# A change to a kernel

A Trainium2 kernel in raw Bass. Each change is traced through the code before it is run; then its result is given, and at the end why.

## The inputs

From the reference program:

~~~python
D_MODEL = 1024
BATCH = 1
SEQ = 256
DEPTH = 2
BRANCH_WIDTH = 512
N_BRANCHES = 3
SWA_Q_HEADS = 8
SWA_KV_HEADS = 2
SWA_GROUP = SWA_Q_HEADS // SWA_KV_HEADS
SWA_HEAD_DIM = BRANCH_WIDTH // SWA_Q_HEADS
WINDOW = 128
N_BUCKETS = 32
MAX_DISTANCE = 128
CONV_CHANNELS = BRANCH_WIDTH
CONV_WIDTH = 31
MLA_HEADS = 8
MLA_Q_RANK = 256
MLA_KV_RANK = 128
MLA_NOPE_DIM = 64
MLA_ROPE_DIM = 32
MLA_V_DIM = BRANCH_WIDTH // MLA_HEADS
ROPE_THETA = 10000.0
Q_BLOCK = 128
D_FF = 4 * D_MODEL
EPS = 1e-6
NEG_INF = -1e30
IN_SPLIT_SIZES = (
    SWA_Q_HEADS * SWA_HEAD_DIM,
    SWA_KV_HEADS * SWA_HEAD_DIM,
    SWA_KV_HEADS * SWA_HEAD_DIM,
    2 * CONV_CHANNELS,
    MLA_Q_RANK,
    MLA_KV_RANK,
    MLA_ROPE_DIM,
    N_BRANCHES * D_MODEL,
)
IN_COLS = sum(IN_SPLIT_SIZES)
IN_SPLIT_POINTS = tuple(sum(IN_SPLIT_SIZES[: i + 1]) for i in range(len(IN_SPLIT_SIZES) - 1))
DEPTH_2 = 1
GRID_W = 64
CTX_LEN = 256
H_RET = 4
RET_DK = 128
RET_DV = 128
RET_W = H_RET * RET_DV
def setup_inputs(seed=0):
    out = dict(first_inputs(seed))
    for name, value in second_inputs(seed + 1).items():
        if name != "x":
            out[name + "_2"] = value
    return out
def setup_inputs(seed=0):
    import zlib
    import numpy as np
    out = dict(_drawn_inputs(seed))
    spreads = {}
    factors = {'swa_sinks': 5.902,
     'g_q_norm': 4.025,
     'g_kv_norm': 3.303,
     'b_conv_ln': 3.579,
     'norm_mix_post_2': 4.203,
     'norm_ffn_post_2': 6.246,
     'gdn_a_log_2': 2.812,
     'ret_gn_w_2': 4.008,
     'gdn_norm_w_2': 4.677}
    for name, (base, spread) in spreads.items():
        noise = np.random.default_rng([zlib.crc32(name.encode()), seed]).standard_normal(out[name].shape)
        drawn = base * np.exp(spread * noise) if base else spread * noise
        out[name] = jnp.asarray(drawn.astype(out[name].dtype))
    for name, factor in factors.items():
        out[name] = (out[name] * factor).astype(out[name].dtype)
    return out
~~~

## The kernel

This version passes the check below. Parts that the changes do not touch are left out, as marked.

~~~python
from contextlib import ExitStack
import numpy as np
import concourse.bass as bass
import concourse.mybir as mybir
ALU = mybir.AluOpType
ACT = mybir.ActivationFunctionType
AX = mybir.AxisListType
F32 = mybir.dt.float32
I32 = mybir.dt.int32
F32R = mybir.dt.float32r
P = 128
D = 1024
T = 256
KT = D // P
LAYERS = 2
# ... lines 16 to 19 left out
N_BUCKETS = 32
FF_TILES = 32
SEG = ((0, 128), (128, 384))
CHUNK = 4096
SLOTS = 4
MOD_CHUNKS = 12
LAYER_CHUNKS = 32
# ... lines 27 to 29 left out
EXPERTS = 64
# ... lines 31 to 60 left out
ORDER_OF_UNITS = unit_order()
# ... lines 62 to 83 left out
LP_COLS = _at
# ... lines 85 to 149 left out
def at(l, per_layer, n):
    return l * per_layer + n
def build(nc, stream, experts, params_once, params_layer, consts, positions, ctx_t, x_t, small, wt_rows, out):
    with ExitStack() as ctx:
        def sb(name, shape, dt=F32):
            return ctx.enter_context(nc.sbuf_tensor(name, shape, dt))
        def sem(name):
            return ctx.enter_context(nc.semaphore(name))
        ps = ctx.enter_context(nc.psum_tensor("ps", [P, 8, 512], F32))
# ... lines 159 to 163 left out
        xT = sb("xT", [P, KT, T])
# ... lines 165 to 167 left out
        lay_all = sb("lay_all", [P, LAYERS, LP_COLS])
        ones = sb("ones", [P, P])
        modT = sb("modT", [P, 48, 2])
        def carve(at_, *dims):
            n = int(np.prod(dims))
            v = arena[:, at_:at_ + n]
            if len(dims) == 1:
                return v
            names = "abc"[:len(dims)]
            return v.rearrange(f"p ({' '.join(names)}) -> p {' '.join(names)}", **dict(zip(names, dims)))
# ... lines 178 to 197 left out
        sq_in = carve(26112, KT, T)
        ARENA_AT = SLOTS * CHUNK
        slot_raw = [placed(f"slot_{n}", CHUNK * n, [CHUNK], F32) for n in range(SLOTS)]
# ... lines 201 to 203 left out
        hm_lo = placed("h_mlp_rest", ARENA_AT + 23552, [KT, T])
        ff_hi = placed("ff_rounded", ARENA_AT, [FF_TILES, T])
# ... lines 206 to 211 stand in the diff
        bias = sb("bias", [P, HEADS, 384])
        rope_at = -(-nc.sbuf_base // 32) * 32
# ... lines 214 to 223 left out
        esum = sb("esum", [P, 3, 4])
# ... lines 225 to 235 left out
        def V_(name, k):
            return vec[:, VP[name] + k:VP[name] + k + 1]
# ... lines 238 to 243 stand in the diff
        free = [sem(f"bank_free_{b}") for b in range(2)]
        v_chain = sem("vector_step")
        a_chain = sem("scalar_step")
        s_ones = sem("ones_set")
# ... lines 248 to 251 left out
        s_x = sem("x_loaded")
        s_reach = sem("bias_masks_ready")
        s_bf = sem("bias_tiles_full")
        s_bc = sem("bias_tiles_copied")
# ... lines 256 to 261 stand in the diff
        s_cn = sem("latents_normed")
# ... lines 263 to 309 left out
        def wait_chunk(pe, l, c):
            pe.wait_ge(landed[c % SLOTS], at(l, 16 * LAYER_CHUNKS // SLOTS, 16 * (c // SLOTS + 1)))
        NCHUNK = MOD_CHUNKS + LAYERS * LAYER_CHUNKS + MIX_CHUNKS
        LAYER_AT = MOD_CHUNKS
        MIX_AT = MOD_CHUNKS + LAYERS * LAYER_CHUNKS
        MOD_FIRST = 4
        RK, RV, GK, GV, RQ, GQ, MIX_REST = (MIX_AT + c for c in range(7))
        ORDER = [LAYER_AT + c for c in range(LAYERS * LAYER_CHUNKS)]
        ORDER += [c for c in range(MOD_FIRST)] + [RK, 4, RQ, GK, 5, GQ, 6, GV, 7, RV, 8, 9, 10, 11]
        ORDER += [c for c in range(MIX_REST, NCHUNK)]
        assert sorted(ORDER) == list(range(NCHUNK))
# ... lines 321 to 340 left out
        def store_bias(sp):
            sp.wait_ge(s_bc, 6)
            rows = bias_rows.rearrange("(q g) h k -> q (g h) k", g=QG)
            for j in range(QG):
                for i in range(6):
                    src = bias_tile(i)[N_BUCKETS * j:N_BUCKETS * (j + 1), :]
                    if i < 2:
                        q0 = 4 * (QG * i + j)
                        dst = rows[q0:q0 + 4, :, 0:128].rearrange("q g k -> g q k")
                        sp.dma_start(dst, src.rearrange("p (q k) -> p q k", q=4)).then_inc(s_bs, 16)
                    else:
                        q0 = 2 * (QG * (i - 2) + j)
                        dst = rows[q0:q0 + 2, :, 128:384].rearrange("q g k -> g q k")
                        sp.dma_start(dst, src.rearrange("p (q k) -> p q k", q=2)).then_inc(s_bs, 16)
        def load_bias(sp):
            sp.wait_ge(s_bs, 16 * 6 * QG)
            sp.dma_start(bias[:, :, :], bias_rows).then_inc(s_bl, 16)
# ... lines 358 to 372 left out
        ctxT = bias[:, :, :].rearrange("p h k -> p (h k)")[:, 0:KT * T].rearrange("p (k t) -> p k t", k=KT)
        sq_x = carve(23552, KT, T)
# ... lines 375 to 380 stand in the diff
        buf = [[carve(12036 + 3072 * d + 512 * n, RH, C) for n in range(6)] for d in range(2)]
# ... lines 382 to 441 left out
        part = [work[0:EXPERTS, 620 + n:621 + n] for n in range(4)]
# ... lines 443 to 480 left out
        STEPS = [(q, s) for q in range(2) for s in range(2)]
# ... lines 482 to 488 stand in the diff
        F2 += ["gcol", "rkv100", "rkv101", "oret2", "oret3"]
        for q, s in STEPS:
            for d in range(2):
                F2 += [f"Gr{q}{s}{d}"]
            for d in range(2):
                F2 += [f"KK{q}{s}{d}", f"Br{q}{s}{d}"]
            if q:
                F2 += [f"KQ{q}{s}{d}" for d in range(2)]
            i = STEPS.index((q, s))
            F2 += [f"early{3 * i}"] if i else ["early0", "early1"]
            for n in range(4):
                F2 += [f"U{n}_{q}{s}{d}" for d in range(2)]
                if n == 0:
                    F2 += [f"early{3 * i + 1}"] if i else []
                    continue
                F2 += [f"W{w}{n}_{q}{s}{d}" for w in range(2) for d in range(2)]
                for d in range(2):
                    F2 += ([f"XU{n}_{q}{s}{d}"] if n < 3 else []) + [f"UX{n}_{q}{s}{d}"]
            F2 += [f"w{q}{s}{d}" for d in range(2)] + [f"v{q}{s}{d}" for d in range(2)]
            if q:
                F2 += [f"Gq{q}{s}{d}" for d in range(2)] + [f"o{q}{s}{d}" for d in range(2)]
            F2 += [f"S{q}{s}{d}" for d in range(2)] + [f"early{3 * i + 2}"]
        F2 += [f"ga{i}" for i in range(2, 6)] + ["ryT0", "ryT1", "gyT0", "gyT1", "ga6", "ga7"]
        F2 += [f"wr{i}" for i in range(4)] + [f"wg{i}" for i in range(4)] + [f"wo{i}" for i in range(4)] + ["mnorm", "fnorm"]
        F2_AT = {name: n for n, name in enumerate(F2)}
        assert len(F2_AT) == len(F2)
# ... lines 515 to 521 stand in the diff
            "combined", "h2_rounded", "silu_done", "gathered_copied", "hidden_copied", "y_by_scalar",
            "h2_rest", "routing", "expert_hidden_ready", "picks_ready", "gives_ready", "y_by_vector",
            "scalar_step_2", "loads2",
# ... lines 525 to 540 left out
        def in_wait(pe, n, c):
            if ENTRIES[n][1] == "main":
                main_wait(pe, n, c)
            elif c == 0:
# ... lines 545 to 560 left out
        def main_free(eng, n, c):
# ... lines 562 to 568 left out
            elif used_by == 1 or m == 0:
# ... lines 570 to 572 left out
        def E_(name):
            return events[name]
        def b2(name):
            return F2_AT[name] % 8
        def bank2(name, *dims):
            v = ps[:, b2(name), :]
            return v if not dims else v.rearrange("p (a b) -> p a b", a=dims[0])
        def room(pe, name):
            if F2_AT[name] >= 8:
                pe.wait_ge(free2[b2(name)], F2_AT[name] // 8)
        def got(eng, name):
            eng.wait_ge(full2[b2(name)], F2_AT[name] // 8 + 1)
        def read(eng, name):
            eng.sem_inc(free2[b2(name)], 1)
# ... lines 587 to 592 left out
        def second_tensor(pe):
            pend = [SLOTS - 1]
            chunk_at = [LAYERS * LAYER_CHUNKS]
            ones_m = ones[:, :]
            def mul(o, lhs, rhs, start, stop, **kw):
                mm = nc.tensor.matmul(o, lhs, rhs, start=start, stop=stop, **kw)
                if pend and start and not stop:
                    mm.then_inc(used[pend.pop()], 1)
                return mm
            def take():
                c = chunk_at[0]
                chunk_at[0] += 1
                pe.wait_ge(landed[c % SLOTS], 16 * (c // SLOTS + 1))
                return slot_raw[c % SLOTS][:, :]
# ... lines 607 to 609 left out
            def done(mm, name):
                mm.then_inc(full2[b2(name)], 1)
            def stats(name, src, nk, n, o=0):
                room(pe, name)
# ... lines 614 to 625 stand in the diff
                for k in range(KT):
                    j = k % 4
                    mm = mul(bank2(f"m{i}", 4)[32 * j:32 * j + 32], csil_w[:, k, :], w[:, k], k < 4, k >= 4)
                done(mm, f"m{i}")
                spent()
            def turn_mod(name, first):
                room(pe, name)
                for i in range(first, first + 4):
                    pe.wait_ge(E_("mod_rows"), i + 1)
                    for f in range(4):
                        o = 2 * (4 * (i - first) + f)
# ... lines 637 to 650 stand in the diff
                    room(pe, f"{nm}{t}")
                    if nm == "rk" and t == 2:
                        pe.wait_ge(E_("normed"), 2)
                    for k in range(KT):
                        if nm == "rk" and t == 0 and k % 2 == 0:
                            pe.wait_ge(E_("modulated"), k // 2 + 1)
                        mm = mul(bank2(f"{nm}{t}"), hT[:, k, t * P:(t + 1) * P], w[:, k * 512:(k + 1) * 512], k == 0, k == KT - 1)
                    done(mm, f"{nm}{t}")
            def conv_features(nm):
                w = take()
                for h in range(4):
                    room(pe, f"{nm}{h}")
                    for k in range(KT):
                        mm = mul(bank2(f"{nm}{h}"), w[:, (h * KT + k) * P:(h * KT + k + 1) * P], hT[:, k, :], k == 0, k == KT - 1)
                    done(mm, f"{nm}{h}")
                spent()
            def features(names, w, rhs, nk, o=0):
                for i, name in enumerate(names):
                    room(pe, name)
                    for j in range(2):
                        for k in range(nk):
                            a = o + ((2 * i + j) * nk + k) * P
                            mm = mul(bank2(name, 2)[:, j, :], w[:, a:a + P], rhs(k), k == 0, k == nk - 1)
                    done(mm, name)
            def unit_sums(names, src, first):
                for i, name in enumerate(names):
                    pe.wait_ge(E_("unit_squares"), first + i)
                    room(pe, name)
                    done(nc.tensor.matmul(bank2(name), ones_m, src[:, i, :, :].rearrange("p h d -> p (h d)"), start=True, stop=True), name)
            def turned(name, src):
                room(pe, name)
                for h in range(4):
                    mm = nc.tensor.transpose(bank2(name)[:, h * P:(h + 1) * P], src(h), T_("ident", P))
# ... lines 684 to 693 left out
            token_tiles("rk", take(), range(4))
            spent()
            mod_chunk(4)
# ... lines 697 to 699 left out
            mod_chunk(5)
            features(["gqA", "gqB"], take(), xh, KT)
            spent()
            mod_chunk(6)
            conv_features("gv")
            mod_chunk(7)
            room(pe, "gab")
            for t in range(4):
                for k in range(KT):
                    mm = mul(bank2("gab")[:, 16 * t:16 * t + 16], hT[:, k, t * P:(t + 1) * P], w_small[:, 16 * k:16 * k + 16], k == 0, k == KT - 1)
# ... lines 710 to 718 left out
            pe.wait_ge(E_("heads_ready"), 1)
# ... lines 720 to 724 left out
            pe.wait_ge(E_("heads_ready"), 2)
# ... lines 726 to 877 left out
            def squares_part(first):
                def part(k):
                    pe.wait_ge(E_("squares"), first + k // 2)
                    return sq_post[:, k, :]
# ... lines 882 to 887 left out
            for b in range(8):
                pe.wait_ge(free2[b], (len(F2) - b + 7) // 8)
# ... lines 890 to 892 left out
        def experts_tensor(pe):
            mm = nc.tensor.matmul
            ones_m = ones[:, :]
# ... lines 896 to 905 left out
            for t in range(2):
                for k in range(KT):
                    pe.wait_ge(E_("modulated"), 5 + k // 2)
# ... lines 909 to 983 left out
            def rows_of(i, j):
                _, _, first, width = unit_parts(ORDER_OF_UNITS[i])[j]
# ... lines 986 to 1053 left out
        def mod_row(i):
            if i < MOD_FIRST:
                return carve(24364 + 512 * i, 512)
            return (bflat[:, 2048:2560], bflat[:, 2560:3072], rope_cs[:, :, :].rearrange("p a t -> p (a t)"), T_("causal", 512))[i % 4]
        def second_scalar(act):
            link = Step(act, E_("scalar_step_2"))
            A = nc.scalar.activation
# ... lines 1061 to 1067 stand in the diff
            def copy_mod(i):
                got(act, f"m{i}")
                if i >= 2 * MOD_FIRST:
                    act.wait_ge(E_("mod_turned"), i - MOD_FIRST + 1)
# ... lines 1072 to 1086 stand in the diff
            act.wait_ge(E_("normed"), 1)
            for k in range(KT):
                z = A(hT[:, k, 0:T], hT[:, k, 0:T], ACT.Identity, bias=modT[:, k, 1:2], scale=gmix[:, 0, k:k + 1])
                if k % 2:
                    z.then_inc(E_("modulated"), 1)
            act.wait_ge(E_("loads2"), 48)
# ... lines 1093 to 1097 left out
            for t in range(4):
                got(act, f"rk{t}")
                link(A(kr[:, t, :, :].rearrange("p h d -> p (h d)"), bank2(f"rk{t}"), ACT.Copy, scale=float(C ** -0.5)))
                read(act, f"rk{t}")
            act.sem_inc(E_("copied"), 1)
            copy_mod(4)
            for t in (2, 3):
                got(act, f"rq{t}")
                link(nc.scalar.copy(qr[:, t - 2, :, :].rearrange("p h d -> p (h d)"), bank2(f"rq{t}")))
                read(act, f"rq{t}")
# ... lines 1108 to 1112 left out
            def conv_read(name, n):
                act.wait_ge(E_("conv_inputs"), n)
                read(act, name)
# ... lines 1116 to 1118 left out
            copy_mod(5)
# ... lines 1120 to 1122 left out
            copy_mod(6)
            for h in range(4):
                act.wait_ge(E_("convs"), h + 1)
                link(A(gkT[:, h, :], gkT[:, h, :], ACT.Silu))
                A(gkt[:, h, :, :].rearrange("p h d -> p (h d)"), gkT[:, h, :], ACT.Square).then_inc(E_("unit_squares"), 1)
# ... lines 1128 to 1130 left out
            for i in range(2):
                act.wait_ge(E_("convs"), 2 * i + 6)
                link(A(gqT[:, 2 * i:2 * i + 2, :], gqT[:, 2 * i:2 * i + 2, :], ACT.Silu))
                A(gvt[:, i, :, :].rearrange("p (a h) d -> p a (h d)", a=2), gqT[:, 2 * i:2 * i + 2, :], ACT.Square).then_inc(E_("unit_squares"), 1)
            copy_mod(7)
            got(act, "gab")
            link(nc.scalar.copy(ab, ps[:, b2("gab"), 0:64].rearrange("p (t c) -> p t c", t=4)))
            read(act, "gab")
            act.sem_inc(E_("copied"), 1)
            def copy_values(t):
                got(act, f"rv{t}")
                link(nc.scalar.copy(vr[:, t, :, :].rearrange("p h d -> p (h d)"), bank2(f"rv{t}")))
                read(act, f"rv{t}")
# ... lines 1144 to 1264 left out
            for i in range(4):
                got(act, f"wo{i}")
                A(sq_post[:, 2 * i:2 * i + 2, :], bank2(f"wo{i}", 2), ACT.Square, scale=0.5).then_inc(E_("squares"), 1)
            act.wait_ge(E_("mean_squares"), 12)
            A(stat3[:, 0:T], stat3[:, 0:T], ACT.Sqrt).then_inc(E_("roots"), 1)
            for i in range(4):
                act.wait_ge(E_("x_steps"), i + 5)
                A(sq_post[:, 2 * i:2 * i + 2, :], xT[:, 2 * i:2 * i + 2, :], ACT.Square).then_inc(E_("squares"), 1)
            act.wait_ge(E_("mean_squares"), 13)
            A(stat3[:, T:2 * T], stat3[:, T:2 * T], ACT.Sqrt).then_inc(E_("roots"), 1)
            for i in range(4):
# ... lines 1276 to 1278 left out
                z.then_inc(E_("modulated"), 1)
            experts_scalar(act, link)
        def experts_scalar(act, link):
# ... lines 1282 to 1317 left out
            A(token_of[:, 6:7], ones[:, 0:1], ACT.Sqrt)
            act.wait_ge(E_("combined"), UNITS)
            for t in range(2):
                for half in range(2):
                    z = A(xg[1].rearrange("p k s -> p (k s)")[:, 1024 * t + 512 * half:1024 * t + 512 * half + 512], ps[:, 4 + 2 * t + half, :], ACT.Square,
                          accum_out=y_sum[:, 2 * t + half:2 * t + half + 1])
            z.then_inc(E_("squares"), 1)
# ... lines 1325 to 1327 left out
            for half in range(2):
                A(y_norm[:, 0, 512 * half:512 * half + 512], ps[:, 4 + half, :], ACT.Identity, scale=y_scale[:, 0:1]).then_inc(E_("y_by_scalar"), 1)
# ... lines 1330 to 1332 left out
        def sync_tail(sp):
            for s in range(SLOTS):
                sp.wait_ge(used[s], NCHUNK // SLOTS + 1)
            def load(row, n, c):
                at_ = main_at_ring(n, c)
                place = main_place[at_][:, :]
                if c == 2:
                    return sp.dma_start(place, row[:, CHUNK:]).then_inc(main_landed[at_], 16)
                half = row[:, 0:CHUNK].rearrange("p (m h n) -> p h m n", m=4, h=2)[:, c]
                return sp.dma_start(place.rearrange("p (m n) -> p m n", m=4), half).then_inc(main_landed[at_], 16)
            for c in range(3):
                load(experts[EXPERTS], 0, c)
            sp.wait_ge(E_("routing"), 4)
            for n, c in PIECES[3:]:
                r = ENTRIES[n][2]
                e = sp.value_load(rank_expert[0:1, r:r + 1], min_val=0, max_val=EXPERTS - 1)
                main_free(sp, n, c)
                load(experts[bass.ds(e, 1), :, :].rearrange("a p n -> (a p) n"), n, c)
            for half in range(2):
                sp.wait_ge(E_("x_out"), half + 1)
                sp.dma_start(out[:, 4 * half:4 * half + 4, :], xT[:, 4 * half:4 * half + 4, :]).then_inc(s_out, 16)
            sp.wait_ge(s_out, 32)
# ... lines 1355 to 1373 left out
        def second_vector(dve):
            link = Step(dve, E_("vector_step_2"))
            tt, ts, stt = nc.vector.tensor_tensor, nc.vector.tensor_scalar, nc.vector.scalar_tensor_tensor
# ... lines 1377 to 1382 stand in the diff
            nc.vector.reciprocal(stat2[:, 0:T], stat2[:, 0:T]).then_inc(E_("mean_squares"), 1)
            dve.wait_ge(E_("roots"), 1)
            for k in range(KT):
# ... lines 1386 to 1391 stand in the diff
                for n in range(2):
                    z = tt(modT[:, first:last, n], bank2(name)[:, 0:2 * (last - first)].rearrange("p (f n) -> p f n", n=2)[:, :, n],
                           b_mod[:, first:last], ALU.add)
                link(z)
                read(dve, name)
                for n in scales:
                    link(ts(modT[:, 8 * n:8 * n + 8, :], modT[:, 8 * n:8 * n + 8, :], 1.0, None, ALU.add))
            for name, o, n in (("cnorm", T, 2), ("xnorm", 0, 3)):
# ... lines 1400 to 1402 left out
                read(dve, name)
                nc.vector.reciprocal(st, st).then_inc(E_("mean_squares"), 1)
                dve.wait_ge(E_("roots"), n)
                dve.wait_ge(E_("loads2"), 16) if o else dve.wait_ge(E_("x_steps"), 4)
                link(tt(hT[:, :, T - o:2 * T - o], ctxT if o else xT[:, :, :], heads_row(st, KT), ALU.mult))
            add_mod("mt0", 0, 4 * MOD_FIRST, (1,))
# ... lines 1409 to 1421 left out
            def conv3(dst, src, tap):
                w = [vec[:, cw + 3 * tap + i:cw + 3 * tap + i + 1] for i in range(3)]
                link(ts(dst, src(0), w[0], None, ALU.mult))
                link(stt(dst, src(1), w[1], dst, ALU.mult, ALU.add))
                link(stt(dst, src(2), w[2], dst, ALU.mult, ALU.add))
                dve.sem_inc(E_("convs"), 1)
            dve.wait_ge(E_("loads2"), 48)
# ... lines 1429 to 1441 left out
            dve.sem_inc(E_("heads_ready"), 1)
# ... lines 1443 to 1488 left out
            dve.sem_inc(E_("heads_ready"), 1)
# ... lines 1490 to 1705 left out
            for i in range(4):
                got(dve, f"wo{i}")
                dve.wait_ge(E_("squares"), i + 10)
# ... lines 1709 to 1717 left out
            for i in range(4):
                pair2 = slice(2 * i, 2 * i + 2)
                link(tt(mo[:, pair2, :], mo[:, pair2, :], heads_row(stat3[:, 0:T], 2), ALU.mult))
                tt(xT[:, pair2, :], xT[:, pair2, :], mo[:, pair2, :], ALU.add).then_inc(E_("x_steps"), 1)
# ... lines 1722 to 1726 left out
            for i in range(4):
                pair2 = slice(2 * i, 2 * i + 2)
                tt(h2T[:, pair2, :], xT[:, pair2, :], heads_row(stat3[:, T:2 * T], 2), ALU.mult).then_inc(E_("normed"), 1)
# ... lines 1730 to 1795 left out
            def hidden(dst, src, bank, weight, n):
                dve.wait_ge(E_("silu_done"), n)
                if weight is None:
                    tt(dst, src, ps[:, bank, 256:512], ALU.mult).then_inc(E_("expert_hidden_ready"), 1)
                else:
                    stt(dst, src, weight, ps[:, bank, 256:512], ALU.mult, ALU.mult).then_inc(E_("expert_hidden_ready"), 1)
# ... lines 1802 to 1865 left out
            for first in (LIGHT_SLOT, SPARE_SLOT):
                for j in range(2):
                    at_ = first + 64 * j
# ... lines 1869 to 1893 left out
            dve.wait_ge(E_("squares"), 18)
# ... lines 1895 to 1901 left out
            for k in range(KT):
                dve.wait_ge(E_("turned"), 4 + k // 2 + 1)
                z = stt(xT[:, k, :], ps[:, k // 2, (k % 2) * T:(k % 2) * T + T], gpost2[:, k:k + 1], xT[:, k, :], ALU.mult, ALU.add)
                if k % 4 == 3:
                    z.then_inc(E_("x_out"), 1)
# ... lines 1907 to 1918 stand in the diff
                    store_bias(sp)
                    load_bias(sp)
            sync_tail(sp)
# ... lines 1922 to 1925 left out
        def _(pe):
            ones_m = ones[:, :]
# ... lines 1928 to 1930 left out
            def mul(o, lhs, rhs, start, stop):
                mm = nc.tensor.matmul(o, lhs, rhs, start=start, stop=stop)
                if pending and start and not stop:
                    mm.then_inc(used[pending.pop()], 1)
                return mm
# ... lines 1936 to 1938 left out
            pe.wait_ge(s_ones, 1)
            for l in range(LAYERS):
                def tiles(name, chunk, offset, lhs_cols, rhs, nk, half, rows=slice(0, P)):
                    for k in range(nk):
                        o = offset + k * lhs_cols
                        mm = mul(pair(name)[rows, half, :], slot_raw[chunk % SLOTS][:, o:o + lhs_cols], rhs(k), k == 0, k == nk - 1)
                    return mm
                def done(mm, name, chunk=None):
# ... lines 1947 to 1968 stand in the diff
                wait_chunk(pe, l, 1)
                wait_free(pe, "kv", l)
                tiles("kv", 1, 0, P, h, KT, 0)
                for t in range(2):
                    for k in range(KT):
                        mm = nc.tensor.matmul(pair("kv")[:, 1, t * P:(t + 1) * P], hx[:, k, t * P:(t + 1) * P],
                                              slot_raw[1][:, 1024 + k * P:1024 + (k + 1) * P], start=(k == 0), stop=(k == KT - 1))
# ... lines 1976 to 1986 left out
                for i in range(4):
                    if i == 2:
                        pe.wait_ge(s_cq, at(l, 3, 2))
                        wait_free(pe, "c_norm", l)
                        for k in range(2):
                            nc.tensor.matmul(pair("c_norm")[:, 0, :], ones_m, csq[:, k, :], start=(k == 0), stop=(k == 1))
                        done(nc.tensor.matmul(pair("c_norm")[:, 1, :], ones_m, csq[:, 2, :], start=True, stop=True), "c_norm")
# ... lines 1994 to 2012 left out
                for t in range(2):
                    wait_free(pe, f"vup{t}", l)
                    done(nc.tensor.matmul(ps[:, bank_of(f"vup{t}"), :], ckvT[:, 0, t * P:(t + 1) * P],
                                          slot_raw[2][:, 3328:3840], start=True, stop=True), f"vup{t}")
# ... lines 2017 to 2083 left out
                def conv_mean():
                    pe.wait_ge(s_cv, at(l, 1, 1))
                    wait_free(pe, "conv_mean", l)
                    for k in range(4):
                        mm = mul(pair("conv_mean")[:, 0, :], ones_m, conv[:, k, :], k == 0, k == 3)
                    done(mm, "conv_mean")
                def conv_var():
                    pe.wait_ge(s_cc, at(l, 1, 1))
                    wait_free(pe, "conv_var", l)
                    for k in range(4):
                        mm = mul(pair("conv_var")[:, 0, :], ones_m, upad[:, k, 0:T], k == 0, k == 3)
# ... lines 2095 to 2124 left out
                def three(o, n, k, lo, x_hi, x_lo, start, stop, first):
                    pe.wait_ge(s_wl, at(l, 32, n + 1))
                    hi = w_hi[:, n % 3, k * P:(k + 1) * P]
                    if first:
                        mul(o, hi, x_hi, start, False)
# ... lines 2130 to 2132 left out
                    if first and n:
                        mm.then_inc(s_wu, 1)
                    return nc.tensor.matmul(o, lo, x_hi, start=False, stop=stop)
                for i in range(16):
# ... lines 2137 to 2145 left out
                            mm = three(pair(f"up{i}")[:, j, :], i, j * KT + k, slot_lo[c % SLOTS][:, o:o + P], hm_hi[:, k, :], hm_lo[:, k, :],
                                       k == 0, k == KT - 1, j == 0 and k == 0)
# ... lines 2148 to 2157 stand in the diff
                    for j in range(2):
                        c = 24 + 2 * i + j
# ... lines 2160 to 2169 left out
        def gate_conv(act, l):
            act.wait_ge(s_cv, at(l, 1, 1))
            act.wait_ge(s_cl, at(l, 2, 1))
            nc.scalar.activation(upad[:, :, 0:T], conv[:, :, :], ACT.Square).then_inc(s_cc, 1)
# ... lines 2174 to 2180 left out
        @block.scalar
        def _(act):
# ... lines 2183 to 2201 stand in the diff
                nc.scalar.copy(kv[:, :, :], pair("kv")).then_inc(free[bank_of("kv")], 1)
                wait_read(act, "kv", l)
# ... lines 2204 to 2206 left out
                nc.scalar.activation(csq[:, 0:2, :], pair("cq"), ACT.Square).then_inc(s_cq, 1)
                nc.scalar.copy(cqT[:, :, :], pair("cq")).then_inc(free[bank_of("cq")], 1)
                wait_full(act, "ckv", l)
                nc.scalar.activation(csq[:, 2, :], pair("ckv")[:, 0, :], ACT.Square).then_inc(s_cq, 1)
# ... lines 2211 to 2256 left out
                def exps(n):
                    act.wait_ge(s_nm, at(l, 16, n + 1))
                    for t, (a, e) in enumerate(SEG):
                        mm = nc.scalar.activation(probs[:, n % 3, a:e], probs[:, n % 3, a:e], ACT.Exp,
                                                  bias=nmax[:, n % 3, t:t + 1], accum_out=esum[:, n % 3, t:t + 1])
# ... lines 2262 to 2286 left out
                def round_half(n):
# ... lines 2288 to 2291 left out
                    nc.scalar.copy(w_hi[:, n % 3, :], slot_raw[c % SLOTS][:, (n % 2) * 2048:(n % 2) * 2048 + 2048]).then_inc(s_wh, 1)
# ... lines 2293 to 2295 left out
                for i in range(4):
                    wait_read(act, f"out{i}", l)
                    for k in (2 * i, 2 * i + 1):
                        z = nc.scalar.activation(hm_hi[:, k, :], xT[:, k, :], ACT.Identity, scale=L_(l, "g_mlp", k))
                    z.then_inc(s_hh, 1)
                nc.scalar.activation(sq_mlp[:, :, :], xT[:, :, :], ACT.Square).then_inc(s_sq, 1)
                if l == LAYERS - 1:
                    act.dma_start(ctxT, ctx_t).then_inc(E_("loads2"), 16)
                for i in range(16):
# ... lines 2305 to 2309 left out
                    nc.scalar.activation(ff_hi[:, 2 * i:2 * i + 2, :], relu[:, i % 2, :].rearrange("p (h t) -> p h t", h=2), ACT.Square).then_inc(s_hh, 1)
# ... lines 2311 to 2316 stand in the diff
        def _(dve):
            link = Step(dve, v_chain)
            tt, ts, stt = nc.vector.tensor_tensor, nc.vector.tensor_scalar, nc.vector.scalar_tensor_tensor
            nc.vector.memset(ones[:, :], 1.0)
            for k in range(4):
                z = nc.vector.memset(upad[:, k, 0:CONV_W - 1], 0.0)
# ... lines 2323 to 2329 stand in the diff
                nc.vector.tensor_reduce(lane[:, :], id4.rearrange("p (g b) -> p b g", g=QG), AX.X, ALU.add)
# ... lines 2331 to 2380 left out
            for l in range(LAYERS):
                ts(half_w[:, :], lay_all[:, l, LP["w_dw"]:LP["w_dw"] + 4 * CONV_W], 0.5, None, ALU.mult)
                def over_tokens(n):
                    return stat[:, 0, :].rearrange("p (o t) -> p o t", o=1).broadcast_to([P, n, T])
                def mean_square(n):
                    dve.wait_ge(s_st, at(l, 2, n))
                    link(ts(stat[:, 0, :], ps[:, SUM_BANK, 0:T], 1.0 / D, EPS, ALU.mult, ALU.add))
# ... lines 2388 to 2393 stand in the diff
                q_scaled(0)
                for k in (0, 4):
                    z = tt(hx[:, k:k + 4, :], x_gained(l)[:, k:k + 4, :], over_tokens(4), ALU.mult)
# ... lines 2397 to 2402 stand in the diff
                nc.vector.memset(upad[:, :, 0:CONV_W - 1], 0.0)
# ... lines 2404 to 2526 left out
                def rest_half(n):
# ... lines 2528 to 2530 left out
                    tt(slot_lo[c % SLOTS][:, o], slot_raw[c % SLOTS][:, o], w_hi[:, n % 3, :].bitcast(F32), ALU.subtract).then_inc(s_wl, 1)
                for i in range(4):
                    wait_full(dve, f"out{i}", l)
                    xs = xT[:, 2 * i:2 * i + 2, :]
# ... lines 2535 to 2539 left out
                    for k in (2 * i, 2 * i + 1):
                        z = stt(hm_lo[:, k, :], xT[:, k, :], L_(l, "g_mlp", k), hm_hi[:, k, :].bitcast(F32), ALU.mult, ALU.subtract)
                    z.then_inc(s_h, 1)
                for i in range(16):
                    dve.wait_ge(s_hh, at(l, 20, 4 + i + 1))
                    r = relu[:, i % 2, :].rearrange("p (h t) -> p h t", h=2)
# ... lines 2546 to 2557 stand in the diff
                        xs = xT[:, 2 * i:2 * i + 2, :]
# ... lines 2559 to 2580 left out
def _features(w, first, count, width=P):
    return [_tiles(w, np.arange(first + i * width, first + (i + 1) * width)) for i in range(count)]
# ... lines 2583 to 2600 left out
    S = 2064
# ... lines 2602 to 2612 left out
def arrays_of(i):
    a = {k: np.asarray(v) for k, v in i.items()}
    stream = [_chunks(_features(a["w_mod_2"][0], 0, 48))]
    for l in range(LAYERS):
# ... lines 2617 to 2619 left out
    stream = np.concatenate(stream)
# ... lines 2621 to 2666 left out
~~~

## The check

Each version is built for the chip and then run in the instruction-level simulator with its race detector on. The run must end, and the outputs must be finite and agree with the reference within bounds. A version can fail by a data race, a semaphore race, a deadlock, NaN or inf, wrong values, a read of memory that it has not written, or a refusal by the build. The simulator fills memory that was never written with NaN and refuses most reads of bytes that still belong to an earlier tile.

## Change 1, to the kernel above

~~~diff
--- before.py
+++ after.py
@@ -206,6 +206,7 @@
         ff_lo = placed("ff_rest", ARENA_AT + 8192, [FF_TILES, T])
         sq_mlp = carve(14336, KT, T)
         SUM_BANK = 6
+        ctx_sq = carve(26112, KT, T)
         def x_gained(l):
             return carve(23552 if l else 6144, KT, T)
         bias_at = -(-nc.sbuf_base // 32) * 32
@@ -238,6 +239,9 @@
         def L_(l, name, k):
             return lay_all[:, l, LP[name] + k:LP[name] + k + 1]
         s_load = sem("inputs_loaded")
+        s_lay = sem("layer_params_loaded")
+        s_first = sem("first_half_chunk_landed")
+        s_x2 = sem("x_second_half_loaded")
         landed = [sem(f"chunk_landed_{s}") for s in range(SLOTS)]
         used = [sem(f"chunk_used_{s}") for s in range(SLOTS)]
         full = [sem(f"bank_full_{b}") for b in range(2)]
@@ -256,6 +260,7 @@
         s_bs = sem("bias_rows_stored")
         s_bl = sem("bias_landed")
         s_sq = sem("squares_ready")
+        s_ss = sem("squares_summed")
         s_var = sem("variance_ready")
         s_std = sem("deviation_ready")
         s_h = sem("h_ready")
@@ -375,6 +380,7 @@
         sq2 = carve(12036, KT, 2 * T)
         bflat = bias[:, :, :].rearrange("p h k -> p (h k)")
         kr = bflat[:, 0:2048].rearrange("p (t h d) -> p t h d", t=4, h=RH)
+        ctx_sums = bflat[:, 2048:3072].rearrange("p (k t) -> p k t", k=4)
         o_ret = bflat[:, 2048:3072].rearrange("p (t h d) -> p t h d", t=2, h=RH)
         o_gdn = qr
         stat2 = carve(11012, 2 * T)
@@ -482,7 +488,7 @@
         def tile_of(q, s, d):
             return 2 * q + (s if d == 0 else 1 - s)
         RET_STEPS = [(q, s, d) for q, s in STEPS[:3] for d in range(2)]
-        F2 = ["fin", "cnorm", "m0", "m1", "xnorm"] + [f"m{i}" for i in range(2, MOD_FIRST)] + ["mt0"] + [f"rk{t}" for t in range(4)]
+        F2 = ["down2", "down3", "m0", "cnorm", "fin"] + [f"m{i}" for i in range(1, MOD_FIRST)] + ["xnorm", "mt0"] + [f"rk{t}" for t in range(4)]
         F2 += ["m4", "rq2", "rq3"] + [f"gk{h}" for h in range(4)] + ["m5", "gqA", "gqB", "m6"] + [f"gv{h}" for h in range(4)] + ["m7", "gab"]
         F2 += [f"l2k{h}" for h in range(4)] + ["rv0", "rv1", "l2qA", "l2qB", "rv2", "rv3", "mt1", "m8", "krT2", "krT3", "qrT2", "qrT3", "m9"]
         F2 += [f"gkt{t}" for t in range(4)] + ["m10", "rkv000", "rkv001", "gvt0", "gvt1", "m11", "rkv010", "rkv011", "gvt2", "gvt3", "mt2"]
@@ -515,7 +521,7 @@
         full2 = [sem(f"result_full_{b}") for b in range(8)]
         free2 = [sem(f"result_free_{b}") for b in range(8)]
         events = {name: sem(name) for name in (
-            "squares", "modulated", "unit_squares", "heads_ready",
+            "squares", "pairs_summed", "modulated", "unit_squares", "heads_ready",
             "decay_ready", "ret_keys_scaled", "ret_scores", "ret_scores_decayed",
             "spread", "level_mask", "inverse", "u_copied", "rhs", "w_copied", "spread_q", "vnew", "queries", "tail", "heads_normed", "branch_inputs", "merged2",
             "tables_full", "turned", "gathered", "gate_up_half", "gate_up_done", "hidden_turned", "down_done",
@@ -614,12 +620,6 @@
                 for k in range(nk):
                     mm = mul(bank2(name)[:, o:o + n], ones_m, src(k), k == 0, k == nk - 1)
                 done(mm, name)
-            def x_squares(src, first):
-                def part(k):
-                    pe.wait_ge(E_("squares"), first + k // 2)
-                    return src[:, k, :]
-                return part
-            stats("fin", x_squares(sq_x, 1), KT, T)
             def mod_chunk(i):
                 w = take().rearrange("p (f k n) -> p k f n", f=4, k=KT)
                 room(pe, f"m{i}")
@@ -637,14 +637,18 @@
                         mm = nc.tensor.matmul(bank2(name)[:, o:o + 2], mod_row(i)[:, f * P:(f + 1) * P], lane[:, 0:2], start=True, stop=True)
                     mm.then_inc(E_("mod_turned"), 1)
                 done(nc.tensor.matmul(bank2(name)[:, 64:66], mod_row(first + 3)[:, 0:P], lane[:, 0:2], start=True, stop=True), name)
-            pe.wait_ge(E_("squares"), 5)
-            stats("cnorm", lambda k: sq2[:, k, T:2 * T], KT, T)
+            for name in ("down2", "down3"):
+                pe.sem_inc(full2[b2(name)], 1)
             pe.wait_ge(s_csil, 1)
             mod_chunk(0)
-            mod_chunk(1)
-            stats("xnorm", x_squares(sq2[:, :, 0:T], 6), KT, T)
-            for i in range(2, MOD_FIRST):
+            pe.wait_ge(E_("pairs_summed"), 1)
+            stats("cnorm", lambda k: ctx_sums[:, k, :], 2, T)
+            pe.wait_ge(E_("pairs_summed"), 2)
+            stats("fin", lambda k: sq_x[:, k, :], 2, T)
+            for i in range(1, MOD_FIRST):
                 mod_chunk(i)
+            pe.wait_ge(E_("pairs_summed"), 3)
+            stats("xnorm", lambda k: sq2[:, k, 0:T], 2, T)
             turn_mod("mt0", 0)
             def token_tiles(nm, w, tiles):
                 for t in tiles:
@@ -1061,7 +1065,6 @@
             for i in range(4):
                 act.wait_ge(s_end, 4 * (LAYERS - 1) + i + 1)
                 A(sq_x[:, 2 * i:2 * i + 2, :], xT[:, 2 * i:2 * i + 2, :], ACT.Square).then_inc(E_("squares"), 1)
-            act.wait_ge(E_("loads2"), 16)
             act.wait_ge(s_end, 4 * LAYERS)
             act.dma_start(c2, consts[:, CP_FIRST:]).then_inc(E_("loads2"), 16)
             act.dma_start(w_small, small).then_inc(E_("loads2"), 16)
@@ -1072,15 +1075,16 @@
                 nc.scalar.copy(mod_row(i), bank2(f"m{i}")).then_inc(E_("mod_rows"), 1)
                 act.wait_ge(E_("mod_rows"), i + 1)
                 read(act, f"m{i}")
-            A(sq2[:, :, T:2 * T], ctxT, ACT.Square).then_inc(E_("squares"), 1)
             act.wait_ge(E_("mean_squares"), 1)
             A(stat2[:, 0:T], stat2[:, 0:T], ACT.Sqrt).then_inc(E_("roots"), 1)
+            copy_mod(0)
             for i in range(4):
                 act.wait_ge(E_("x_steps"), i + 1)
                 A(sq2[:, 2 * i:2 * i + 2, 0:T], xT[:, 2 * i:2 * i + 2, :], ACT.Square).then_inc(E_("squares"), 1)
+            copy_mod(1)
             act.wait_ge(E_("mean_squares"), 2)
             A(stat2[:, T:2 * T], stat2[:, T:2 * T], ACT.Sqrt).then_inc(E_("roots"), 1)
-            for i in range(MOD_FIRST):
+            for i in range(2, MOD_FIRST):
                 copy_mod(i)
             act.wait_ge(E_("mean_squares"), 3)
             A(stat2[:, 0:T], stat2[:, 0:T], ACT.Sqrt).then_inc(E_("roots"), 1)
@@ -1377,6 +1381,14 @@
             cp, red = nc.vector.tensor_copy, nc.vector.tensor_reduce
             def inv(a, src, n):
                 link(ts(a, src, 1.0 / n, EPS, ALU.mult, ALU.add))
+            for name in ("down2", "down3"):
+                read(dve, name)
+            def sum_pairs(sq, first):
+                for i in range(1, 4):
+                    dve.wait_ge(E_("squares"), first + i)
+                    link(tt(sq[:, 0:2, :], sq[:, 0:2, :], sq[:, 2 * i:2 * i + 2, :], ALU.add))
+                dve.sem_inc(E_("pairs_summed"), 1)
+            sum_pairs(sq_x, 2)
             got(dve, "fin")
             inv(stat2[:, 0:T], bank2("fin")[:, 0:T], D)
             read(dve, "fin")
@@ -1386,6 +1398,7 @@
                 z = stt(xT[:, k, :], xT[:, k, :], V_("g_final", k), stat2[:, 0:T], ALU.mult, ALU.mult)
                 if k % 2:
                     z.then_inc(E_("x_steps"), 1)
+            sum_pairs(sq2[:, :, 0:T], 6)
             b_mod = vec[:, VP["b_mod"]:VP["b_mod"] + 48]
             def add_mod(name, first, last, scales):
                 got(dve, name)
@@ -1907,12 +1920,17 @@
         block = ctx.enter_context(nc.Block())
         @block.sync
         def _(sp):
-            sp.dma_start(xT[:, :, :], x_t).then_inc(s_x, 16)
+            sp.dma_start(lay_all[:, :, :], params_layer).then_inc(s_lay, 16)
+            for n in range(2):
+                sp.dma_start(xT[:, 4 * n:4 * n + 4, :], x_t[:, 4 * n:4 * n + 4, :]).then_inc((s_x, s_x2)[n], 16)
+            sp.dma_start(slot_raw[0][:, 0:2048], stream[ORDER[0], :, 0:2048]).then_inc(s_first, 16)
+            sp.dma_start(slot_raw[0][:, 2048:], stream[ORDER[0], :, 2048:]).then_inc(landed[0], 16)
             sp.dma_start(pos_i[:, :], positions).then_inc(s_load, 16)
             sp.dma_start(cst[:, :], consts[:, 0:CP_FIRST]).then_inc(s_load, 16)
             sp.dma_start(vec[:, :], params_once).then_inc(s_load, 16)
-            sp.dma_start(lay_all[:, :, :], params_layer).then_inc(s_load, 16)
             for i, chunk in enumerate(ORDER):
+                if i == 0:
+                    continue
                 sp.wait_ge(used[i % SLOTS], i // SLOTS + 1)
                 sp.dma_start(slot_raw[i % SLOTS][:, :], stream[chunk]).then_inc(landed[i % SLOTS], 16)
                 if i == 5:
@@ -1947,22 +1965,23 @@
                     mm.then_inc(full[bank_of(name)], 1)
                 h = lambda k: hx[:, k, :]
                 def sums_in():
-                    for k in range(KT):
-                        pe.wait_ge(s_sq, at(l, 9, 2 * (k // 2) + 2))
-                        mm = mul(ps[:, SUM_BANK, 0:T], ones_m, sq_in[:, k, :], k == 0, k == KT - 1)
+                    pe.wait_ge(s_ss, at(l, 2, 1))
+                    for k in range(2):
+                        mm = mul(ps[:, SUM_BANK, 0:T], ones_m, sq_in[:, k, :], k == 0, k == 1)
                     mm.then_inc(s_st, 1)
                 def gained(k):
-                    pe.wait_ge(s_sq, at(l, 9, 2 * (k // 2) + 1))
+                    pe.wait_ge(s_sq, at(l, 9, k // 2 + 1))
                     return x_gained(l)[:, k, :]
-                if l == 0:
-                    sums_in()
-                wait_chunk(pe, l, 0)
                 for i in range(2):
+                    if l == 0 and i == 0:
+                        pe.wait_ge(s_first, 16)
+                    else:
+                        wait_chunk(pe, l, 0)
                     wait_free(pe, f"q{i}", l)
                     for j in range(2):
                         mm = tiles(f"q{i}", 0, (2 * i + j) * 1024, P, gained, KT, j)
                     done(mm, f"q{i}")
-                    if l and i == 0:
+                    if i == 0:
                         sums_in()
                 spent(0)
                 pe.wait_ge(s_h, at(l, 5, 1))
@@ -2148,10 +2167,10 @@
                     done(mm, f"up{i}")
                     if i % 2 == 1:
                         spent(c)
-                    if i == 1:
-                        pe.wait_ge(s_sq, at(l, 9, 9))
-                        for k in range(KT):
-                            mm = mul(ps[:, SUM_BANK, 0:T], ones_m, sq_mlp[:, k, :], k == 0, k == KT - 1)
+                    if i == 3:
+                        pe.wait_ge(s_ss, at(l, 2, 2))
+                        for k in range(2):
+                            mm = mul(ps[:, SUM_BANK, 0:T], ones_m, sq_mlp[:, k, :], k == 0, k == 1)
                         mm.then_inc(s_st, 1)
                 for i in range(4):
                     wait_free(pe, f"down{i}", l)
@@ -2183,19 +2202,23 @@
             link = Step(act, a_chain)
             for l in range(LAYERS):
                 if l == 0:
-                    act.wait_ge(s_x, 16)
-                    act.wait_ge(s_load, 16 * 4)
+                    act.wait_ge(s_ones, 1)
+                    nc.scalar.activation(esum[:, 0, 0:1], ones[:, 0:1], ACT.Identity)
+                    act.wait_ge(s_lay, 16)
                 for i in range(4):
                     if l:
                         act.wait_ge(s_end, 4 * (l - 1) + i + 1)
+                    elif i % 2 == 0:
+                        act.wait_ge((s_x, s_x2)[i // 2], 16)
                     for k in (2 * i, 2 * i + 1):
                         z = nc.scalar.activation(x_gained(l)[:, k, :], xT[:, k, :], ACT.Identity, scale=L_(l, "g_mix", k))
                     z.then_inc(s_sq, 1)
+                for i in range(4):
                     nc.scalar.activation(sq_in[:, 2 * i:2 * i + 2, :], xT[:, 2 * i:2 * i + 2, :], ACT.Square).then_inc(s_sq, 1)
                 act.wait_ge(s_var, at(l, 3, 1))
                 nc.scalar.activation(stat[:, 0, :], stat[:, 0, :], ACT.Sqrt).then_inc(s_std, 1)
                 if l == 0:
-                    act.wait_ge(s_load, 16 * 4)
+                    act.wait_ge(s_load, 16 * 3)
                     nc.scalar.activation(csil[:, :, 0], vec[:, VP["c"]:VP["c"] + 8], ACT.Exp, scale=-1.0)
                     nc.scalar.activation(csil[:, :, 1], vec[:, VP["c_ctx"]:VP["c_ctx"] + 8], ACT.Exp, scale=-1.0).then_inc(s_sil, 1)
                 wait_full(act, "kv", l)
@@ -2311,6 +2334,9 @@
                     round_half(i + 3)
                 for n in range(19, 32):
                     round_half(n)
+                    if l == LAYERS - 1 and n == 21:
+                        act.wait_ge(E_("loads2"), 16)
+                        nc.scalar.activation(ctx_sq[:, :, :], ctxT, ACT.Square).then_inc(E_("squares"), 1)
                 link.restart()
             second_scalar(act)
         @block.vector
@@ -2323,7 +2349,7 @@
             link(z)
             dve.sem_inc(s_ones, 1)
             nc.vector.memset(csil_w[:, :, :], 0.0)
-            dve.wait_ge(s_load, 16 * 4)
+            dve.wait_ge(s_lay, 16)
             def bias_masks():
                 link(nc.vector.tensor_copy(pos_f[:, :], pos_i[:, 0:T]))
                 id4 = T_("ident", P)
@@ -2388,6 +2414,10 @@
                 def q_scaled(i):
                     wait_full(dve, f"q{i}", l)
                     tt(qT[:, 2 * i:2 * i + 2, :], pair(f"q{i}"), over_tokens(2), ALU.mult).then_inc(free[bank_of(f"q{i}")], 1)
+                for i in range(1, 4):
+                    dve.wait_ge(s_sq, at(l, 9, 4 + i + 1))
+                    z = link(tt(sq_in[:, 0:2, :], sq_in[:, 0:2, :], sq_in[:, 2 * i:2 * i + 2, :], ALU.add))
+                dve.sem_inc(s_ss, 1)
                 mean_square(1)
                 nc.vector.reciprocal(stat[:, 0, :], stat[:, 0, :]).then_inc(s_var, 1)
                 dve.wait_ge(s_std, at(l, 3, 1))
@@ -2397,6 +2427,7 @@
                 z.then_inc(s_h, 1)
                 q_scaled(1)
                 if l == 0:
+                    dve.wait_ge(s_load, 16 * 3)
                     bias_masks()
                     silu_of_c()
                     angles()
@@ -2546,12 +2577,22 @@
                     link(tt(r, r, r, ALU.mult))
                     tt(ff_lo[:, 2 * i:2 * i + 2, :], r, ff_hi[:, 2 * i:2 * i + 2, :].bitcast(F32), ALU.subtract).then_inc(s_hd, 1)
                     rest_half(i + 3)
-                    if i == 3:
+                    if i == 1:
+                        dve.wait_ge(s_sq, at(l, 9, 9))
+                        for n in (4, 2):
+                            link(tt(sq_mlp[:, 0:n, :], sq_mlp[:, 0:n, :], sq_mlp[:, n:2 * n, :], ALU.add))
+                        dve.sem_inc(s_ss, 1)
+                    if i == 5:
                         mean_square(2)
                         link(nc.vector.reciprocal(stat[:, 0, :], stat[:, 0, :]))
                 for n in range(19, 34):
                     if n < 32:
                         rest_half(n)
+                    if l == LAYERS - 1 and n == 23:
+                        dve.wait_ge(E_("squares"), 1)
+                        link(tt(ctx_sums, ctx_sq[:, 0:4, :], ctx_sq[:, 4:8, :], ALU.add))
+                        link(tt(ctx_sums[:, 0:2, :], ctx_sums[:, 0:2, :], ctx_sums[:, 2:4, :], ALU.add))
+                        dve.sem_inc(E_("pairs_summed"), 1)
                     i = (n - 21) // 4
                     if n in (21, 25, 29, 33):
                         wait_full(dve, f"down{i}", l)
~~~

### Trace

1. Inventory, in diff order.
   - `ctx_sq` is carved at 26112, the bytes of `sq_in`. New semaphores are `s_lay`, `s_first`, `s_x2`, `s_ss` and the event `pairs_summed`.
   - `ctx_sums` is `bflat[2048:3072]`.
   - `F2` gains `down2`, `down3` and reorders its head.
   - PE reorders `m0`, `cnorm`, `fin`, `m1..m3`, `xnorm`; each sum takes 2 matmuls instead of 8.
   - ACT moves the context square into the last layer and interleaves `copy_mod`. DVE gains `sum_pairs`.
   - SP splits the `xT` load and chunk 0, moves `lay_all` first and skips `i == 0`.
   - `s_sq` is renumbered in the layers, the MLP sum moves from `i == 1` to `i == 3`, and DVE pair sums are added.

2. `s_sq` per layer. ACT now makes four gained increments (1..4), four squares (5..8), then `sq_mlp` (9). `gained(k)` waits `k//2+1`: k=0 gives 1, k=4 gives 3, k=7 gives 4. DVE waits `4+i+1`: 6, 7, 8 for i=1, 2, 3. Value 6 covers pairs 0 and 1, and 8 covers pair 3. Layer 1 adds 9. The total is still 9, so the later base holds.

3. Does PE see the finished sum? Each DVE add is wrapped in `link`, and `dve.sem_inc(s_ss, 1)` follows. PE waits `at(l,2,1)` and reads `sq_in[:, 0:2]`. The pairs hold k = 0,2,4,6 and 1,3,5,7, so two matmuls add all eight. `k == 0` has start true and stop false, so the slot release in `mul` can still fire.

4. Layer 0 loads. ACT waits `s_lay` 16, `s_x` at i=0 and `s_x2` at i=2, which match halves 0..3 and 4..7. `s_load` now receives three DMAs, and the shown waits are 48. `half_w` reads only `lay_all`, after `s_lay`. `bias_masks` reads `pos_i` and the constants after DVE waits 48; ACT reads `vec` after 48. Each wait asks for the full total of its semaphore, as the Trainium skill's page on DMA requires. The lines between the function definitions are left out.

5. Chunk 0. The first 2048 columns raise `s_first`, the rest raise `landed[0]`. q0 uses offsets 0 and 1024, so columns 0..2047; q1 uses 2048..4095 after `landed[0]` 16. Chunk 4 waits `used[0]` at 2, and PE releases that only after q1. The skipped wait was for 1. The code producing that initial increment is left out, but slot 0 has no earlier printed user. Counts of `landed[0]` remain 16 per chunk.

6. The warm activation reads `ones` after `s_ones` and writes `esum[:, 0, 0:1]`. Later `exps` write that word after ACT's wait on `s_var`, which DVE raises after its waits for `s_sq` increments that ACT makes after the warm activation. Nothing reads the warm value in between.

7. MLP sum. `sq_mlp` is 14336..16384, while `ff_lo` reaches 14336 at i=12. DVE sums at i=1, PE reads after up3, and DVE waits for `s_st` at i=5 in `mean_square(2)`. The i=12 write therefore follows both reads. Is there a cycle? PE at up3 needs half 3, written by DVE at i=0. DVE at i=1 needs up1 and half 4, whose `w_hi` place 1 is released by PE starting n=2. PE does that before its new wait. The up1 chunk is released by the first `mul` of up2.

8. Context square. ACT at n=21 waits `loads2` 16, and the other two DMAs on that semaphore are issued later by ACT, so the first 16 can only be the context. The region 26112..28160 already takes `sq_in` for layer 1 while layer 0's down matmuls run, so it is not an `ff` or `w_hi` region. Could it hold an up operand? n=21 follows the rounding into place 0, last used by n=18, which is a down half; the wait itself is left out. PE is then beyond the ups.

9. DVE at n=23 waits `squares` 1, adds 8 to 4 to 2 with links, and raises `pairs_summed` to 1. The destination `bflat[2048:3072]` is disjoint from `ctxT` at 0..2048. The attention bias is consumed before the MLP. `mod_row(4)` reuses 2048..2560 only after the `rk` copies, and PE issued `cnorm` before `rk`.

10. `squares` now runs 1 for context, 2..5 for `sq_x`, 6..9 for `sq2`. `sum_pairs(sq_x, 2)` waits 3, 4, 5; `sum_pairs(..., 6)` waits 7, 8, 9. The later `i + 10` still starts from 9. `pairs_summed` goes 1, 2, 3 in DVE order, matching the PE waits.

11. Banks from `F2`: down2 0, down3 1, m0 2, cnorm 3, fin 4, m1 5, m2 6, m3 7, xnorm 0, mt0 1, rk0 2. m0 and cnorm may run before DVE finishes reading the down banks. The placeholders reserve banks 0 and 1; `bank_of` is left out. If banks 2 and 3 held up results, the down matmuls already depended on those reads. fin waits `pairs_summed` 2, after every DVE down read.

12. xnorm has index 8, so `room` asks `free2[0] >= 1`, supplied by `read(dve, "down2")`. That is a plain increment, but xnorm also waits `pairs_summed` 3, after linked DVE work. `full2[0]` is 1 from the PE increment and 2 from xnorm, and `got` asks 2. mt0 follows likewise on bank 1. Later banks move by two, an even shift.

13. Overlap of `mod_row(0)` at 24364..24876 with `sq_x` at 23552..25600: `copy_mod(0)` comes after ACT waits `mean_squares` 1. That follows fin, so both DVE adds and PE reads are complete. `mod_row(3)` at 25900..26412 touches `ctx_sq`; it follows m3, which PE issues after `pairs_summed` 2.

14. Cycle test for the head. PE runs m0, cnorm, fin, m1, m2, m3 with no reuse of a bank. ACT roots fin, copies m0, squares x after `x_steps`, copies m1, then roots cnorm. DVE needs `squares` 9 before cnorm, and ACT delivers that without roots 2. xnorm then needs `pairs_summed` 3, already given. `pend` holds slot 3 and is released in m0; m0's slot is released in cnorm's first matmul. Every wait has an earlier producer.

15. Weighing. The riskiest access is m0 and cnorm written early into banks 2 and 3, together with `ctx_sq` during the down phase. The first is covered by the reserved entries `down2`, `down3` and the down matmuls' dependencies, the second by placement at n=21. Residual doubt lies in `bank_of`, unseen fixed-bank uses and unseen `s_load` waits. The forecast is a pass.

Verdict before the run: it passes the check (chance of passing: 80 in 100).

### Result

The version passed the check. It also gave the right result on a Trainium2 chip.

## Why change 1 passed

A near version failed with a data race:

~~~text
PsumBankConflict: PSUM bank conflict (core 0): DVE READ(ps) and the earlier PE WRITE(ps) both use PSUM bank 1, partitions 0-31, and nothing orders them: the earlier instruction is PE instruction #4444 and engine DVE is only synchronized with PE instructions through #4434.
Prior Instruction I-9776 :  PE Matmult out=[dt.float32@ps_set+512:[[4096, 128], [1, 256]]] in=[dt.float32@bias_set+2304:[[3072, 128], [1, 256]], dt.float32@ones_set:[[128, 128], [1, 128]]] start_tensor_calc=False stop_tensor_calc=True tile_size=(128, 128) tile_position=(0, 0)  update:S[result_full_1]++1
[cut]
~~~

From that version to this one:

~~~diff
--- before.py
+++ after.py
@@ -489,5 +489,5 @@
             return 2 * q + (s if d == 0 else 1 - s)
         RET_STEPS = [(q, s, d) for q, s in STEPS[:3] for d in range(2)]
-        F2 = ["m0", "cnorm", "fin"] + [f"m{i}" for i in range(1, MOD_FIRST)] + ["xnorm", "mt0"] + [f"rk{t}" for t in range(4)]
+        F2 = ["down2", "down3", "m0", "cnorm", "fin"] + [f"m{i}" for i in range(1, MOD_FIRST)] + ["xnorm", "mt0"] + [f"rk{t}" for t in range(4)]
         F2 += ["m4", "rq2", "rq3"] + [f"gk{h}" for h in range(4)] + ["m5", "gqA", "gqB", "m6"] + [f"gv{h}" for h in range(4)] + ["m7", "gab"]
         F2 += [f"l2k{h}" for h in range(4)] + ["rv0", "rv1", "l2qA", "l2qB", "rv2", "rv3", "mt1", "m8", "krT2", "krT3", "qrT2", "qrT3", "m9"]
@@ -638,4 +638,6 @@
                     mm.then_inc(E_("mod_turned"), 1)
                 done(nc.tensor.matmul(bank2(name)[:, 64:66], mod_row(first + 3)[:, 0:P], lane[:, 0:2], start=True, stop=True), name)
+            for name in ("down2", "down3"):
+                pe.sem_inc(full2[b2(name)], 1)
             pe.wait_ge(s_csil, 1)
             mod_chunk(0)
@@ -1380,4 +1382,6 @@
             def inv(a, src, n):
                 link(ts(a, src, 1.0 / n, EPS, ALU.mult, ALU.add))
+            for name in ("down2", "down3"):
+                read(dve, name)
             def sum_pairs(sq, first):
                 for i in range(1, 4):
~~~

The easiest place to break is the tail of the last layer. `pairs_summed` reaches 1 at `n == 23`, before DVE takes the later down results at n = 25, 29 and 33, so PE may issue `m0` and `cnorm`, which follow the `down3` matmuls in its queue, while the last of those reads is pending. The printed `full` and `free` semaphores exist only for `range(2)`, so the first block's named results live in banks 0 and 1.

In the near version `F2` began with `m0`, `cnorm`, putting `cnorm` in bank 1. The message names a PE matmul reading `bias_set+2304` (the second `ctx_sums` tile), updating `result_full_1`, and an unordered DVE read of bank 1. That read is likely of `down3`; the message does not print its instruction.

Here `F2 = ["down2", "down3", "m0", "cnorm", "fin"]` puts the early pair in banks 2 and 3. The first reuse of bank 0, `xnorm`, and of bank 1, `mt0`, waits in `room` for `free2` at 1. `read(dve, name)` supplies it, after DVE's layer code. The PE `sem_inc` on `full2` keeps the counts true.

The rule, that engines sharing a bank and quadrant must be ordered, comes from the message and the Trainium skill's PSUM page.

The trace in hindsight. The forecast was right. Steps 11 and 12 decided it: early results in banks 2 and 3, and `xnorm` held by `free2[0]`.

Step 8 is false in "already takes `sq_in` for layer 1 while layer 0's down matmuls run". The squares now follow all four gained passes, so they come after the `s_end` wait for i = 3 and after those matmuls.

Step 11's "If banks 2 and 3 held up results" is a guess. The printed `range(2)` on `full` and `free` gives named results banks 0 and 1 only.

Steps 5, 8 and 11 leaned on left-out lines: the initial `used` increment, the `round_half` wait, `bank_of`. The pass settles the doubts of step 15 for the checked run: fixed-bank uses and `s_load` waits.

To carry over. When a summation is moved ahead of the previous phase's last PSUM reads, list which banks those reads still hold and check that every early result lands elsewhere. Check too that the first reuse of each held bank waits for the reader, with the full and free counts adjusted together.
